# A change to a kernel

A Trainium2 kernel in raw Bass. Each change is traced through the code before it is run; then its result is given, and at the end why.

## The inputs

From the reference program:

~~~python
D_MODEL = 1024
BATCH = 1
SEQ = 512
DEPTH = 2
HEAD_DIM = 64
NSA_Q_HEADS = 6
NSA_KV_HEADS = 2
NSA_HPG = NSA_Q_HEADS // NSA_KV_HEADS
NSA_WIDTH = NSA_Q_HEADS * HEAD_DIM
N_BRANCH = 3
NSA_KV_COLS = N_BRANCH * 2 * NSA_KV_HEADS * HEAD_DIM
CMP_BLOCK = 32
CMP_STRIDE = 16
CMP_HIDDEN = 64
SEL_BLOCK = 64
SEL_TOP_N = 16
WINDOW = 512
FORCE_SCORE = 1.0e4
GLA_HEADS = 6
GLA_DK = 32
GLA_DV = 64
GLA_WIDTH = GLA_HEADS * GLA_DV
GLA_GATE_RANK = 16
GLA_GATE_NORM = 16.0
GLA_CHUNK = 64
POOL_WINDOWS = (2, 4, 8, 16)
POOL_GROUPS = 4
POOL_GROUP = 64
POOL_WIDTH = POOL_GROUPS * POOL_GROUP
MIX_WIDTH = NSA_WIDTH + GLA_WIDTH + POOL_WIDTH
SPLIT_SIZES = (NSA_WIDTH, NSA_KV_COLS, NSA_Q_HEADS * N_BRANCH,
               GLA_HEADS * GLA_DK, GLA_HEADS * GLA_DK, GLA_WIDTH, GLA_GATE_RANK, GLA_WIDTH,
               POOL_WIDTH)
P_IN = sum(SPLIT_SIZES)
D_FF = 4 * D_MODEL
ROPE_THETA = 500000.0
ROPE_DIM = HEAD_DIM // 4
Q_BLOCK = 128
SEL_Q_BLOCK = 32
LN_EPS = 1e-5
NA_QC = 16
def setup_inputs(seed=0):
    out = dict(first_inputs(seed))
    for name, value in second_inputs(seed + 1).items():
        if name != "x":
            out[name + "_2"] = value
    return out
def setup_inputs(seed=0):
    import zlib
    import numpy as np
    out = dict(_drawn_inputs(seed))
    spreads = {}
    factors = {'cmp_pos': 8.815,
     'gla_w_gate2': 2.931,
     'gla_b_gate': 8.0,
     'gla_norm_g': 22.282,
     'pool_scale': 25.904,
     'b_sink_2': 8.0}
    for name, (base, spread) in spreads.items():
        noise = np.random.default_rng([zlib.crc32(name.encode()), seed]).standard_normal(out[name].shape)
        drawn = base * np.exp(spread * noise) if base else spread * noise
        out[name] = __import__('jax').numpy.asarray(drawn.astype(out[name].dtype))
    for name, factor in factors.items():
        out[name] = (out[name] * factor).astype(out[name].dtype)
    return out
~~~

## The kernel

This version passes the check below. Parts that the changes do not touch are left out, as marked.

~~~python
from contextlib import ExitStack, contextmanager
import numpy as np
import concourse.bass as bass
from concourse import mybir
F32 = mybir.dt.float32
F32R = mybir.dt.float32r
ALU = mybir.AluOpType
ACT = mybir.ActivationFunctionType
AX = mybir.AxisListType
P = 128
S = 512
D = 1024
# ... lines 13 to 31 left out
V_N = 222
# ... lines 33 to 80 left out
def together(width, lag=None):
    order = []
    for k in range(DC + (lag or 0)):
        if k < DC:
            order += [(t, k) for t in range(width)]
        if lag is not None and k >= lag:
# ... lines 87 to 98 left out
    at, due = 0, []
# ... lines 100 to 122 left out
def plan_n(order):
    dense = woven(N_PROJ, N_PART, lambda d: False, order, PART_ORDER)
    next(dense)
    at = moved = 0
    def take(n):
# ... lines 128 to 133 left out
        for _ in range(n):
# ... lines 135 to 141 left out
            yield from PLACED.get(at, ())
    yield from take(156)
    for s in range(12):
# ... lines 145 to 164 left out
        for m in LOWERED.get(s, ()):
# ... lines 166 to 239 left out
class Count:
# ... lines 241 to 247 left out
    def at(self, name, back=0, div=1, mult=1):
        v = (self.n.get(name, 0) // div - back) * mult
        for i, per in self.loops:
            k = per.get(name, 0) // div * mult
            if k:
                v = i * k + v
        return v
    def tick(self, name, k=1):
        self.n[name] = self.n.get(name, 0) + k
# ... lines 257 to 266 left out
    def wait(self, sem, k=1):
        self.tick(sem.name, k)
        self.eng.wait_ge(sem, self.at(sem.name))
    @contextmanager
    def loop(self, rounds, **per):
# ... lines 272 to 279 left out
        did = {k: v - start.get(k, 0) for k, v in self.n.items() if v != start.get(k, 0)}
# ... lines 281 to 283 left out
def build(nc, stream, x_t, p_t, small, vecs, tab1, tab_a, tab_b, consts, out):
    n_units = stream.shape[0]
    with ExitStack() as ctx:
        place = [16512]
        def at(name, shape, dt=F32, offset=None):
            size = int(np.prod(shape[1:])) * 4
            if offset is None:
                offset = place[0]
                place[0] += (size + 31) // 32 * 32
            return nc.alloc_sbuf_tensor_at(name, shape, dt, offset=offset)
        def sem(name):
            s = ctx.enter_context(nc.semaphore(name))
            return s
# ... lines 297 to 308 left out
        prod = [at(f"prod{i}", [P, S]) for i in range(2)]
# ... lines 310 to 314 left out
        vec = at("vec", [P, V_N])
# ... lines 316 to 347 left out
        tba = at("tba", [P, A_N], offset=o); o += A_N * 4
        sca = [at(f"sca{i}", [P, 2, 6 * P], offset=o + i * 12 * P * 4) for i in range(2)]; o += 24 * P * 4
        pta = at("pta", [P, 12 * P], offset=o); o += 12 * P * 4
        ao = at("ao", [P, 4, 2, S], F32R, offset=o); o += 4 * 2 * S * 4
        assert o <= mix_at + FF2C * 2 * S * 4
        o = mix_at
        bk = [at(f"bk{i}", [P, S], offset=o + i * S * 4) for i in range(2)]; o += 2 * S * 4
        bq = [at(f"bq{i}", [P, S], offset=o + i * S * 4) for i in range(4)]; o += 4 * S * 4
        bvs = at("bvs", [P, S], offset=o); o += S * 4
        bv = [at(f"bv{i}", [P, QT, P], offset=o + i * QT * P * 4) for i in range(2)]; o += 2 * QT * P * 4
        tbb = at("tbb", [P, B_N], offset=o); o += B_N * 4
        scb = [at(f"scb{i}", [P, 2, 3 * P + 8], offset=o + i * (6 * P + 16) * 4) for i in range(3)]; o += 3 * (6 * P + 16) * 4
        ptb = at("ptb", [P, 6 * P], offset=o); o += 6 * P * 4
        o += (x_at - o) % 512
        bo = at("bo", [P, DC, 2, S], F32R, offset=o); o += DC * 2 * S * 4
        assert o <= mix_at + FF2C * 2 * S * 4
        emb = at("emb", [P, DC, S], offset=mix_at)
        apart_at = [mix_at + 6 * 2 * S * 4, y_at]
        raw_apart = [at(f"raw_apart{i}", [P, UNIT], offset=o) for i, o in enumerate(apart_at)]
        wl_apart = [at(f"wl_apart{i}", [P, UNIT], F32R, offset=o) for i, o in enumerate(apart_at)]
        wh_apart = [at(f"wh_apart{i}", [P, UNIT], F32R, offset=o + UNIT * 4) for i, o in enumerate(apart_at)]
        mx1 = at("mx1", [P, 3, 2, 2])
        nm1 = at("nm1", [P, 3, 2, 2])
        dn1 = at("dn1", [P, 3, 2, 2])
        rd1 = at("rd1", [P, 3, 2, 2])
        mxc = at("mxc", [P, 2, QT])
        dnc = at("dnc", [P, 2, QT])
        mxs = at("mxs", [P, 3, 2, 2])
        nms = at("nms", [P, 3, 2])
        dns = at("dns", [P, 3, 2])
        rdn = at("rdn", [P, 3, 2])
# ... lines 379 to 384 stand in the diff
        apart_in = sem("apart_in")
        hi_done = sem("hi_done")
        split_done = sem("split_done")
        unit_done = sem("unit_done")
        bank_free = [sem(f"bank_free{i}") for i in range(8)]
        relu_done = sem("relu_done")
        mid_hi, mid_ready = sem("mid_hi"), sem("mid_ready")
        sq_done, acc_done = sem("sq_done"), sem("acc_done")
        z_added = sem("z_added")
        gate_made, pair_made = sem("gate_made"), sem("pair_made")
        stat_done, pre_done = sem("stat_done"), sem("pre_done")
        shift_made, shifted, moved_sq, spread_made = (
            sem("shift_made"), sem("shifted"), sem("moved_sq"), sem("spread_made"))
        centred, sq_made, sq_used = sem("centred"), sem("sq_made"), sem("sq_used")
        rstd_ready, normed, affine = sem("rstd_ready"), sem("normed"), sem("affine")
        x_hi, x_ready = sem("x_hi"), sem("x_ready")
        part_made, h_ready = sem("part_made"), sem("h_ready")
        consts_in = sem("consts_in")
        h_in = [sem(f"h_in{i}") for i in range(4)]
        tab_in, sm_in, g2_in, p_in = sem("tab_in"), sem("sm_in"), sem("g2_in"), sem("p_in")
        dve_step, act_step, pool_step = sem("dve_step"), sem("act_step"), sem("pool_step")
        rope_done = sem("rope_done")
        turned, turn_read = sem("turned"), sem("turn_read")
        z_done, gk_act, gk_done = sem("z_done"), sem("gk_act"), sem("gk_done")
        gla_exp, gla_kend = sem("gla_exp"), sem("gla_kend")
        ds_done, st_done = sem("ds_done"), sem("st_done")
        am_done, am_read = sem("am_done"), sem("am_read")
        go_done, go_copied, go_sq, go_stat = sem("go_done"), sem("go_copied"), sem("go_sq"), sem("go_stat")
        go_silu, go_out = sem("go_silu"), sem("go_out")
        mx_hi = sem("mx_hi")
        pooled, pool_mm, pool_read = sem("pooled"), sem("pool_mm"), sem("pool_read")
        cmp_in = sem("cmp_in")
        cmp_mm, cmp_bias, cmp_hid, cmp_out, cmp_ready = (
            sem("cmp_mm"), sem("cmp_bias"), sem("cmp_hid"), sem("cmp_out"), sem("cmp_ready"))
        gate_exp = sem("gate_exp")
        scored, score_read = sem("scored"), sem("score_read")
        max_ready, exp_done, scaled = sem("max_ready"), sem("exp_done"), sem("scaled")
        cmax_ready, cexp_done, cscaled = sem("cmax_ready"), sem("cexp_done"), sem("cscaled")
        blk_turned, blk_read, o_done = sem("blk_turned"), sem("blk_read"), sem("o_done")
        ot_hi, ot_ready = sem("ot_hi"), sem("ot_ready")
        trig_ready, mask_in, rotated = sem("trig_ready"), sem("mask_in"), sem("rotated")
        s_done, s_read, m_ready = sem("s_done"), sem("s_read"), sem("m_ready")
        e_done, p_scaled = sem("e_done"), sem("p_scaled")
        grp_done, grp_read = sem("grp_done"), sem("grp_read")
# ... lines 429 to 434 stand in the diff
            return apart[n == BEHIND_LN] if n in APART else ring[in_ring(n) % 4]
        def raw_of(n):
            return place_of(n, raw, raw_apart)
        def low_of(n):
            return place_of(n, wl, wl_apart)
        def high_of(n):
            return place_of(n, wh, wh_apart)
        SQ_HOMES = {2: prod[0], 3: prod[1], 5: tmp[0], 6: tmp[1], 7: sq[1]}
        def gv_t(rows, t, head):
            return proj[rows, GV + head // 2, t * P + head % 2 * HD:t * P + head % 2 * HD + HD]
        def reads_before(s):
            return s // QT * 18 + (0, 6, 10, 14)[s % QT]
        def key_tile(ch, k):
            return proj[:, ch, k * P:k * P + P]
        def rows(g):
            return slice(g * HD, g * HD + HD)
        def chunk(t):
            return slice(t * P, t * P + P)
        def regrouped(ap):
            return ap.rearrange("p (j c r) -> p r c j", c=4, r=4)
        def grouped(ap):
            return ap.rearrange("p (r c j) -> p r c j", c=4, r=4)
        def ungrouped(ap):
            return ap.rearrange("p (j c r) -> p j c r", c=4, r=4)
        def grouped_src(ap):
            return ap.rearrange("p (r c j) -> p j c r", c=4, r=4)
        def b_home(d):
            kind, i = B_TILES[d][0], int(B_TILES[d][1])
            return bq[i % 4] if kind == "q" else bk[i] if kind == "k" else bvs
        def b_ropes(qc):
            return sum(n[0] != "v" for n in B_TILES[:B_TILES.index(f"q{qc}") + 1])
        def b_scores(s, g):
# ... lines 467 to 469 left out
        def _(sp):
# ... lines 471 to 482 left out
            for k in (0, 1, 2, 6, 3, 4, 7, 5):
                if k < LAST:
                    sp.wait_ge(h_ready, 7 * DC + k + 1)
# ... lines 486 to 490 left out
        def _(pool):
# ... lines 492 to 494 left out
            pool.dma_start(vec[:, :], vecs).then_inc(consts_in, 16)
# ... lines 496 to 498 left out
            def acc_read():
                k = c.n.get("stats", 0)
# ... lines 501 to 503 left out
            def square_sums(direct=1, homes={}):
# ... lines 505 to 507 left out
                for m in range(1, DC - direct):
                    c.wait(sq_done)
                    k = (2 if m == 1 else 1) + (direct - 1 if m == DC - direct - 1 else 0)
                    pool.tensor_tensor(acc[:, :], sq[0][:, :] if m == 1 else acc[:, :],
                                       homes.get(m, sq[m % 2])[:, :], ALU.add).then_inc(acc_done, k)
                    c.wait(acc_done, k)
                c.tick("sq_done", direct)
            def z_sums():
# ... lines 516 to 519 left out
                for m in range(DC - 2):
                    pool.wait_ge(bank_free[homes[m]], used[m])
                    if m:
                        pool.tensor_tensor(acc[:, :], h[:, 0, :] if m == 1 else acc[:, :], h[:, m, :],
                                           ALU.add).then_inc(z_added, 1)
                        c.wait(z_added)
            def moved_sums():
                acc_read()
                def add(m, first):
                    pool.tensor_tensor(acc[:, :], h[:, 0, :] if first else acc[:, :], h[:, m, :], ALU.add).then_inc(z_added, 1)
# ... lines 530 to 532 left out
                for m in range(4):
                    pool.wait_ge(bank_free[homes[m]], used[m])
                    if m:
                        add(m, m == 1)
                c.wait(shift_made)
                c.wait(shifted, DC)
                for m in range(DC - 1):
# ... lines 540 to 542 left out
                    if m:
                        add(m, m == 1)
                        pool.tensor_tensor(rs_in[:, :], sq[0][:, :] if m == 1 else rs_in[:, :], sq[m % 2][:, :],
                                           ALU.add).then_inc(sq_used, 2 if m == 1 else 1)
# ... lines 547 to 552 left out
            def window_sums(k):
# ... lines 554 to 556 left out
                for _ in range(2 + 2 * k):
                    pool.tensor_copy(nxt[:, 0:w], cur[:, 0:w])
                    link(pool.tensor_tensor(nxt[:, w:S], cur[:, w:S], cur[:, 0:S - w], ALU.add))
                    w *= 2
                    res[w] = nxt
                    cur, nxt = nxt, b if nxt is a else a
# ... lines 563 to 569 left out
            def first_mixers(order):
                c.start(banks_first)
                for stage, k in plan_n(order):
                    if stage == "unit" and k < N_PROJ:
                        b = c.next_tile()
                        if k in ROPED:
# ... lines 576 to 580 left out
                            pool.tensor_tensor(ap, ap, rt, ALU.add).then_inc(rope_done, 1)
# ... lines 582 to 584 left out
                    elif stage == "part":
# ... lines 586 to 590 left out
                        if 0 < k < 4:
                            pool.tensor_tensor(acc[:, :], h[:, 0, :] if k == 1 else acc[:, :], h[:, k, :],
                                               ALU.add).then_inc(z_added, 1)
# ... lines 594 to 618 left out
            def rope(ap, sin):
                k = c.n.get("rope", 0)
                rt = prod[k % 2][:, :]
                pool.wait_ge(bank_free[c.b], c.at(f"used{c.b}"))
                link(pool.tensor_tensor(rt, rt, sin, ALU.mult))
                pool.tensor_tensor(ap, ap, rt, ALU.add).then_inc(rotated, 1)
# ... lines 625 to 675 left out
            for k in range(LAST, DC):
                c.wait(y_scaled)
                pool.tensor_tensor(h[:, k, :], h[:, k, :], tmp[k % 2][:, :], ALU.add).then_inc(h_added, 1)
        @block.tensor
        def _(pe):
# ... lines 681 to 691 left out
            def unit(dst, src, chunks, start, stop, ready=None):
                pe.wait_ge(split_done, c.at("unit") + 1)
                for j, kc in enumerate(chunks):
                    if ready is not None:
                        c.wait(ready)
                    mm = piece(dst, c.n.get("unit", 0), kc % 8 * P, src, kc, start and j == 0,
# ... lines 698 to 710 left out
            def abreast(u, t, kc, width, summed=True):
                if t == 0:
                    c.wait(x_hi)
# ... lines 714 to 729 left out
            def first_tiles(order, summed=True, before=None):
                u = c.n["unit"]
                width = max(t for t, _ in order)
                for t, kc in order:
                    if kc == 0:
                        if before is not None:
# ... lines 736 to 745 left out
            def read_all():
                pe.wait_ge(bank_free[c.b], c.at(f"used{c.b}"))
                if c.n.get("pairs", 0):
                    pe.wait_ge(ot_ready, c.n["pairs"])
            def stat(added, n, last, made=None):
                c.wait(added, n)
                pe.matmul(bank[2][:, :], ones[:, :], acc[:, :], start=True, stop=False)
                if made is None:
# ... lines 754 to 766 left out
            def stat_few(first, then):
                c.tick("acc_done", DC - 1)
                for n, src in enumerate(first + [acc] + then):
                    if src is acc:
                        pe.wait_ge(acc_done, c.at("acc_done"))
                        c.tick("sq_done", DC - len(first) - len(then))
                    else:
                        pe.wait_ge(sq_done, c.at("sq_done") + 1 + (DC - len(first) - len(then) if src in first else 0))
                        c.tick("sq_done")
                    mm = pe.matmul(bank[2][:, :], ones[:, :], src[:, :], start=n == 0, stop=n == len(first) + len(then))
# ... lines 777 to 816 left out
            def turn(groups, banks=(4, 5)):
                for g in groups:
                    k, n = c.n.get("turn", 0), len(banks)
# ... lines 820 to 892 left out
            def group_bank1():
                if c.n.get("group1", 0):
# ... lines 895 to 1003 left out
            for layer in range(DEPTH):
                unit0[0] = c.n.get("unit", 0)
# ... lines 1006 to 1121 left out
            def group_bank():
                if c.n.get("group", 0):
# ... lines 1124 to 1268 left out
        def _(act):
            c = Count(act)
            def split(k=1):
                for _ in range(k):
                    n = c.n.get("split", 0)
                    if n < n_units:
# ... lines 1275 to 1279 left out
                        act.activation(high_of(n)[:, :], raw_of(n)[:, :], ACT.Copy).then_inc(hi_done, 1)
# ... lines 1281 to 1286 left out
            def rstd(src, e, dst=rs):
                link(act.activation(dst[:, :], src, ACT.Ln, bias=eps[:, e:e + 1]))
                act.activation(dst[:, :], dst[:, :], ACT.Exp, scale=-0.5).then_inc(rstd_ready, 1)
            def square(k):
                n = c.n.get("sqm", 0)
                if n >= 2:
                    act.wait_ge(sq_used, n - 1)
                act.activation(sq[k % 2][:, :], h[:, k, :], ACT.Square).then_inc(sq_made, 1)
                c.tick("sqm")
            def moved_spread():
                c.wait(stat_done)
                act.activation(tmp[0][:, :], bank[2][:, :], ACT.Square).then_inc(moved_sq, 1)
                c.wait(spread_made)
                rstd(rs[:, :], 0)
                c.tick("sq_used", DC)
                c.tick("centred", DC)
            def layer_norm(g, b, to_x, after=None, wide=False):
                for k in range(DC):
                    c.wait(normed)
                    bias = vec[:, b + k:b + k + 1]
                    if to_x:
                        act.activation(x[:, k, 0, :], prod[k % 2][:, :], ACT.Identity, bias=bias).then_inc(x_hi, 1)
                        c.tick("affine")
                    act.activation(h[:, k, :], prod[k % 2][:, :], ACT.Identity, bias=bias).then_inc(affine, 1)
                    if after is not None:
                        after(k)
                if wide:
                    begin()
            def begin():
                c.wait(unit_done)
                split()
                c.tick("begun")
            def pre_chunk(g, k, ready):
                c.wait(ready)
                act.activation(x[:, k, 0, :], h[:, k, :], ACT.Copy, scale=vec[:, g + k:g + k + 1]).then_inc(x_hi, 1)
                square(k)
            def unit_over():
                if c.n.get("begun", 0):
                    c.n["begun"] -= 1
                else:
                    c.wait(unit_done)
            def pre_rstd():
                begin()
# ... lines 1330 to 1342 stand in the diff
                for k in range(n):
                    c.wait(unit_done)
                    if k < n - 1:
                        split(2 if last and k == n - 2 else 1)
                square_of(bank[c.next_tile()][:, :])
                split()
            def square_of(src, homes={}):
                done, j = divmod(c.n.get("sqs", 0), DC)
                done *= DC - 1
                dst = homes.get(j, sq[j % 2])
                if j < 2:
                    if done:
                        act.wait_ge(acc_done, done)
                elif not homes:
                    act.wait_ge(acc_done, done + max(j - 1, 2))
                elif dst is sq[0] or dst is sq[1]:
                    act.wait_ge(acc_done, done + 2)
                act.activation(dst[:, :], src, ACT.Square).then_inc(sq_done, 1)
                c.tick("sqs")
            def log_exp():
                act.preload_act_table_set("natural_log_exp_and_others")
            for k in range(4):
                act.dma_start(h[:, 2 * k:2 * k + 2, :],
                              x_t[2 * k * P:2 * k * P + 2 * P].rearrange("(c p) t -> p c t", p=P)).then_inc(h_in[k], 16)
            log_exp()
            split()
            act.wait_ge(pool_step, 2)
            for k in range(DC):
                if k % 2 == 0:
                    act.wait_ge(h_in[k // 2], 16)
                act.activation(x[:, k, 0, :], h[:, k, :], ACT.Copy).then_inc(x_hi, 1)
            split(2)
            act.wait_ge(consts_in, 48)
            for layer in range(DEPTH):
                def gate_log(i):
                    w, bg = (128, 64)[i], V_BG + 2 * layer + i
                    c.wait(z_done)
                    link(act.activation(gt[0][0:w, i, :], bank[6 + i][0:w, :], ACT.Abs, bias=vec[0:w, bg:bg + 1]))
                    link(act.activation(gt[0][0:w, i, :], gt[0][0:w, i, :], ACT.Exp, scale=-1.0))
                    act.activation(gt[0][0:w, i, :], gt[0][0:w, i, :], ACT.Ln, bias=1.0).then_inc(gk_act, 1)
                def grow(i):
                    w = (128, 64)[i]
                    c.wait(gk_done)
                    act.activation(gt[2][0:w, i, :], gt[0][0:w, i, :], ACT.Exp, scale=1.0 / 16).then_inc(gla_exp, 1)
                    act.activation(gt[1][0:w, i, :], gt[0][0:w, i, :], ACT.Exp, scale=-1.0 / 16).then_inc(gla_exp, 1)
                def end_exp(i):
                    w = (128, 64)[i]
                    c.wait(gk_done)
                    act.activation(gt[0][0:w, i, :], gt[0][0:w, i, :], ACT.Exp, scale=1.0 / 16).then_inc(gla_exp, 1)
                def silu(k):
                    if k:
                        c.wait(go_out)
                    link(act.activation(prod[0][:, :], proj[:, GO + k, :], ACT.Exp, scale=-1.0))
                    link(act.activation(prod[0][:, :], prod[0][:, :], ACT.Ln, bias=1.0))
                    act.activation(prod[0][:, :], prod[0][:, :], ACT.Exp, scale=-1.0).then_inc(go_silu, 1)
                def exps(s, i):
                    if i == QT:
                        c.wait(cmax_ready)
                        act.activation(scc[:, :, :], scc[:, :, :], ACT.Exp, scale=0.125).then_inc(cexp_done, 1)
# ... lines 1402 to 1405 left out
                    act.activation(sc, sc, ACT.Exp, bias=nm1[:, s % 3, g, b:b + 1], scale=0.125,
                                   accum_out=dn1[:, s % 3, g, b:b + 1]).then_inc(exp_done, 1)
                def copy_blocks(s, k):
# ... lines 1409 to 1412 left out
                    if k < QT:
                        act.activation(pt1[:, k * S:k * S + S], bank[6][:, :], ACT.Copy).then_inc(blk_read, 1)
                    else:
                        act.activation(ptc[:, :], bank[6][:, 0:2 * P], ACT.Copy).then_inc(blk_read, 1)
                c.start(banks_first)
                for stage, k in plan_n(BY_TWO if layer else BY_ONE):
# ... lines 1419 to 1433 left out
                    elif stage == "sigmoid" and k == 0:
                        act.wait_ge(turn_read, c.n["turn"])
                        act.activation(gate_c[:, :, :], gate_c[:, :, :], ACT.Exp, scale=-1.0).then_inc(gate_exp, 1)
                    elif stage == "hidden" and k == 1:
                        c.wait(cmp_bias)
                        act.activation(hid[:, :, 0:N_CMP], sq[1][:, 64:128].rearrange("p (a n) -> p a n", a=2)[:, :, 0:N_CMP],
                                       ACT.Exp, scale=-2.0 * 0.7978845608028654).then_inc(gate_exp, 1)
# ... lines 1441 to 1448 left out
                    elif stage == "pools":
                        for k in range(2):
                            c.wait(pool_mm)
                            ps = V_PS + 2 * layer + k
                            act.activation(proj[:, PU + k, :], bank[6 + k][:, :], ACT.Copy, scale=vec[:, ps:ps + 1]).then_inc(pool_read, 1)
                    elif stage == "values_in":
                        c.tick("group1")
                        act.wait_ge(blk_turned, c.n["group1"])
                        act.activation(vtok[:, :, k, :], bank[6][:, :].rearrange("p (t d) -> p t d", t=QT),
                                       ACT.Copy).then_inc(blk_read, 1)
                    elif stage == "mixed":
# ... lines 1460 to 1463 left out
                        act.activation(x[:, 3 + k, 0, :], proj[:, ch, :], ACT.Copy).then_inc(mx_hi, 1)
# ... lines 1465 to 1468 left out
                    elif stage == "shift":
                        c.tick("group1")
                        act.wait_ge(blk_turned, c.n["group1"])
                        act.activation(tmp[1][:, :], bank[6][:, :], ACT.Copy).then_inc(blk_read, 1)
                    elif stage == "out":
                        act.wait_ge(o_done, 12 * layer + 4 * k + 4)
                        act.activation(x[:, k, 0, :], bank[7][:, :], ACT.Copy).then_inc(ot_hi, 1)
                c.tick("shifted", DC)
                for m in range(DC):
# ... lines 1478 to 1484 left out
                    square(m)
# ... lines 1486 to 1489 left out
                def up4(i, counts=()):
                    for k in range(4):
# ... lines 1492 to 1496 left out
                        act.activation(mid[:, i * 4 + k, 0, :], prod[k % 2][:, :], ACT.Copy).then_inc(mid_hi, 1)
# ... lines 1498 to 1511 left out
                for m in range(DC):
# ... lines 1513 to 1516 left out
                    if m >= 5:
                        act.wait_ge(bank_free[b], c.at(f"used{b}"))
                        square(m)
                    if m < DC - 1:
                        split()
                    if m == 4:
                        for k in range(5):
                            c.wait(shifted)
                            square(k)
                        c.tick("shifted", DC - 5)
                moved_spread()
                layer_norm(V_LN + 32 * layer + 16, V_LN + 32 * layer + 24, layer == 0,
                           None if layer == 0 else lambda k: pre_chunk(V_RMS, k, affine))
            def ffn2(embed=False):
                def two(i, counts=()):
                    for k in range(2):
# ... lines 1533 to 1541 left out
                        act.activation(mid[:, i * 2 + k, 0, :], prod[k][:, :], ACT.Copy).then_inc(mid_hi, 1)
# ... lines 1543 to 1548 left out
                if embed:
                    c.wait(p_in, 16)
                    for k in range(2):
                        act.activation(px[:, k, 0, :], pf[:, k, :], ACT.Copy).then_inc(p_hi, 1)
# ... lines 1553 to 1565 left out
            def out_hi(dst, src, n):
                act.wait_ge(v_done, 4 * (n + 1))
                act.activation(dst, src, ACT.Copy).then_inc(o_hi, 1)
            def exps_a(s):
                act.wait_ge(m_ready, s + 1)
                for g in range(2):
                    sc = sca[s % 2][:, g, :]
                    act.activation(sc, sc, ACT.Exp, bias=nms[:, s % 3, g:g + 1], scale=0.125,
                                   accum_out=dns[:, s % 3, g:g + 1]).then_inc(e_done, 1)
            def mixer_a():
                c.start(banks_mixer)
                for stage, k in plan_a():
# ... lines 1578 to 1584 left out
                    elif stage == "turn":
                        c.tick("group")
                        act.wait_ge(grp_done, c.n["group"])
                        act.activation(av[k // A_TILES % 2][:, :, k % A_TILES - A_QK, :],
                                       bank[6][:, :].rearrange("p (t d) -> p t d", t=QT), ACT.Copy).then_inc(grp_read, 1)
                    elif stage == "exps":
                        exps_a(k)
                    elif stage == "blocks":
                        s, i = k
                        c.tick("group")
                        if i < 2:
# ... lines 1596 to 1598 left out
                            act.activation(pta[:, i * S:i * S + S], bank[6][:, :], ACT.Copy).then_inc(grp_read, 1)
# ... lines 1600 to 1602 left out
            def exps_b(s):
                act.wait_ge(m_ready, 16 + s + 1)
                for g in range(2):
                    sc = scb[s % 3][:, g, (3 - len(b_blocks(s))) * P:3 * P + 1]
                    act.activation(sc, sc, ACT.Exp, bias=nms[:, s % 3, g:g + 1], scale=0.125,
                                   accum_out=dns[:, s % 3, g:g + 1]).then_inc(e_done, 1)
            def mixer_b():
                c.start(banks_mixer)
                for stage, k in plan_b():
                    if stage == "unit":
                        unit_over()
                        if k < len(B_TILES):
                            c.next_tile()
                        split_after(k, AFTER_NORM)
                    elif stage == "part":
                        c.next_tile()
                    elif stage == "turn":
                        c.tick("group")
                        act.wait_ge(grp_done, c.n["group"])
                        act.activation(bv[int(B_TILES[k][1])][:, :, :], bank[6][:, :].rearrange("p (t d) -> p t d", t=QT),
                                       ACT.Copy).then_inc(grp_read, 1)
                    elif stage == "exps":
                        exps_b(k)
                    elif stage == "blocks":
                        s, i = k
                        w = (4 if len(b_blocks(s)) == 2 else 3) * P
                        c.tick("group")
                        act.wait_ge(grp_done, c.n["group"])
                        act.wait_ge(v_done, 16 + s)
                        act.activation(ptb[:, i * w:i * w + w], bank[6][:, 0:w], ACT.Copy).then_inc(grp_read, 1)
                    elif stage == "out":
                        out_hi(bo[:, k, 0, :], bank[7][:, :], 4 + k)
                rest(4)
            for layer in range(DEPTH):
                g = V_RMS + 64 * layer
# ... lines 1638 to 1650 stand in the diff
                    if j < 3:
                        act.wait_ge(emb_made, 6 * layer + 3 * n + j + 1)
                    else:
                        c.wait(unit_done)
                    act.activation(emb[:, 4 * n + j, :], bank[EMB_BANKS[n][j]][:, :], ACT.Copy).then_inc(emb_read, 1)
                    if j == 3:
                        split()
                def embeds(k):
                    for n, j in {0: [(0, 2)], 1: [(0, 3)], 2: [(1, 0), (1, 1)], 3: [(1, 2), (1, 3)]}.get(k, []):
                        emb_out(n, j)
# ... lines 1661 to 1667 stand in the diff
                    b = c.next_tile()
                    if k < DC - 1:
                        split_after(2 + k, AFTER_EMBED)
                    if k == DC - 2:
                        split()
                    act.wait_ge(bank_free[b], c.at(f"used{b}"))
                    act.activation(tmp[k % 2][:, :], tmp[k % 2][:, :], ACT.Sigmoid).then_inc(gate_made, 1)
                    for m in {0: [], DC - 2: [DC - 3, DC - 2], DC - 1: [DC - 1]}.get(k, [k - 1]):
                        c.wait(sig_done)
                        square_of(y[:, m, :])
                    if k == DC - 2:
# ... lines 1679 to 1685 stand in the diff
            act.activation(bank[4][:, :], rs[:, :], ACT.Exp, scale=-0.5).then_inc(rstd_ready, 1)
            act.activation(rs_in[:, :], rs[:, :], ACT.Exp, scale=-0.5).then_inc(rs_copied, 1)
            for k in range(LAST, DC):
                c.wait(y_normed)
                act.activation(tmp[k % 2][:, :], tmp[k % 2][:, :], ACT.Copy, scale=vec[:, g + 56 + k:g + 57 + k]).then_inc(y_scaled, 1)
        @block.vector
        def _(dve):
            c = Count(dve)
            def split(k=1):
                for _ in range(k):
                    n = c.n.get("hi_done", 0)
                    if n < n_units:
                        c.wait(hi_done)
                        dve.tensor_tensor(low_of(n)[:, :], raw_of(n)[:, :], high_of(n)[:, :].bitcast(F32),
                                          ALU.subtract).then_inc(split_done, 1)
            def split_after(d, counts):
                split(counts[d] if d < len(counts) else 1)
            def link(ins):
                ins.then_inc(dve_step, 1)
                c.wait(dve_step)
            def free(ins):
                ins.then_inc(bank_free[c.next_tile()], 1)
            def lo_of(dst, src, hi, done):
                dve.tensor_tensor(dst, src, hi.bitcast(F32), ALU.subtract).then_inc(done, 1)
                c.tick(f"made {done.name}")
            def layer_norm(g, to_x, wide=False):
                def centre(k):
                    dve.tensor_tensor(h[:, k, :], h[:, k, :], bank[2][:, :], ALU.subtract).then_inc(centred, 1)
                c.wait(stat_done)
                c.wait(moved_sq)
                c.wait(sq_used, DC)
                dve.tensor_tensor(rs[:, :], bank[3][:, :], tmp[0][:, :], ALU.subtract).then_inc(spread_made, 1)
# ... lines 1718 to 1721 left out
                def scaled(k):
# ... lines 1723 to 1725 left out
                    dve.scalar_tensor_tensor(prod[k % 2][:, :], h[:, k, :], vec[:, g + k:g + k + 1], rs[:, :],
# ... lines 1727 to 1730 left out
                for k in range(DC):
                    if to_x:
                        c.wait(x_hi)
                        dve.scalar_tensor_tensor(x[:, k, 1, :], prod[k % 2][:, :], vec[:, g + 8 + k:g + 9 + k],
                                                 x[:, k, 0, :].bitcast(F32), ALU.add, ALU.subtract).then_inc(x_ready, 1)
# ... lines 1736 to 1739 left out
                    else:
                        low_part(V_RMS, k)
                    if k + 2 < DC:
                        scaled(k + 2)
                    else:
                        c.wait(affine)
                    if not to_x:
                        add_square(k)
                        if k + 3 < DC:
                            centre(k + 3)
                if wide:
                    c.wait(unit_done)
                    split()
                    c.tick("begun")
            def low_part(g, k):
                c.wait(x_hi)
                dve.scalar_tensor_tensor(x[:, k, 1, :], h[:, k, :], vec[:, g + k:g + k + 1],
                                         x[:, k, 0, :].bitcast(F32), ALU.mult, ALU.subtract).then_inc(x_ready, 1)
                c.tick("made x_ready")
            def add_square(k):
                if k:
                    both = 2 if k == 1 else 1
                    c.wait(sq_made, both)
                    dve.tensor_tensor(acc[:, :], sq[0][:, :] if k == 1 else acc[:, :], sq[k % 2][:, :],
                                      ALU.add).then_inc(sq_used, both)
                    c.wait(sq_used, both)
            def residual(g, pre, then=None):
                c.wait(rstd_ready)
                def part(k):
                    dve.scalar_tensor_tensor(prod[k % 2][:, :], y[:, k, :], vec[:, g + k:g + k + 1], rs[:, :],
                                             ALU.mult, ALU.mult).then_inc(part_made, 1)
                def add(k):
# ... lines 1772 to 1777 stand in the diff
                    low_part(pre, k)
                    if k + 1 < DC:
                        add(k + 1)
                    if k + 2 < DC:
                        part(k + 2)
                    add_square(k)
                    if then is not None:
                        then(k)
                begin()
            def last_residual(g):
                c.wait(rstd_ready)
                def part(k):
                    dve.scalar_tensor_tensor(bank[5 + k % 2][:, :], y[:, k, :], vec[:, g + k:g + k + 1], bank[4][:, :],
                                             ALU.mult, ALU.mult).then_inc(part_made, 1)
                for k in range(LAST):
                    part(k)
                    c.wait(part_made)
                    dve.tensor_tensor(h[:, k, :], h[:, k, :], bank[5 + k % 2][:, :], ALU.add).then_inc(h_ready, 1)
            def unit_over():
                if c.n.get("begun", 0):
                    c.n["begun"] -= 1
                else:
                    c.wait(unit_done)
            def begin():
                c.wait(unit_done)
                split()
                c.tick("begun")
                c.wait(rstd_ready)
            def scale_tile(dst):
                unit_over()
                free(dve.tensor_tensor(dst, bank[c.peek()][:, :], rs_in[:, :], ALU.mult))
            def copy_tile_sq(dst, n, last):
                for k in range(n):
                    c.wait(unit_done)
# ... lines 1812 to 1816 left out
            def turned_into(dst, src, banks=(4, 5)):
                c.wait(turned)
                k = c.n.get("turn", 0)
                dve.tensor_copy(dst, src(bank[banks[k % len(banks)]])).then_inc(turn_read, 1)
                c.tick("turn")
            def gate_sum(layer, i):
# ... lines 1823 to 1827 left out
                link(dve.tensor_scalar(tmp[i][0:w, :], bank[6 + i][0:w, :], vec[0:w, bg:bg + 1], 0.0, ALU.add, ALU.min))
                link(dve.tensor_tensor(tmp[i][0:w, :], tmp[i][0:w, :], gt[0][0:w, i, :], ALU.subtract))
                dve.tensor_tensor_scan(gt[0][0:w, i, :], tb1[0:w, T_RESET:T_RESET + S], tmp[i][0:w, :], 0.0,
                                       ALU.mult, ALU.add).then_inc(gk_done, 1)
            def settled():
                dve.wait_ge(bank_free[c.b], c.at(f"used{c.b}"))
            def decay(i):
# ... lines 1835 to 1838 left out
                link(dve.tensor_copy(prod[1][0:w, i * 8:i * 8 + 8], gt[2][0:w, i, 63::64]))
                link(dve.tensor_tensor(gt[1][0:w, i, :], gt[1][0:w, i, :], proj[0:w, kc, :], ALU.mult))
                b3 = gt[0][0:w, i, :].rearrange("p (n c) -> p n c", c=64)
                link(dve.tensor_copy(prod[0][0:w, 0:8], gt[0][0:w, i, 63::64]))
                last = prod[0][0:w, 0:8].rearrange("p (n o) -> p n o", o=1).broadcast_to([w, 8, 64])
# ... lines 1844 to 1852 left out
            def states():
                link(dve.memset(st_gla[:, 0, :, :], 0.0))
                c.wait(ds_done)
                for n in range(7):
                    for gi, w in enumerate((128, 64)):
                        ins = dve.scalar_tensor_tensor(
                            st_gla[0:w, n + 1, gi, :], st_gla[0:w, n, gi, :], prod[1][0:w, gi * 8 + n:gi * 8 + n + 1],
                            bank[(2, 3, 6, 7)[n % 2 * 2 + gi]][0:w, n // 2 * HD:n // 2 * HD + HD], ALU.mult, ALU.add)
# ... lines 1861 to 1883 left out
            def hidden(k):
                z, u, t = (sq[1][:, i * 64:i * 64 + 64].rearrange("p (a n) -> p a n", a=2) for i in range(3))
                if k == 0:
# ... lines 1887 to 1889 left out
                    for kind in range(2):
                        ins = dve.tensor_scalar(z[:, kind, 0:N_CMP], bank[5][:, kind * 32:kind * 32 + N_CMP],
                                                cmpb[:, kind:kind + 1], None, ALU.add)
                    link(ins)
                    link(dve.tensor_tensor(t[:, :, 0:N_CMP], z[:, :, 0:N_CMP], z[:, :, 0:N_CMP], ALU.mult))
                    link(dve.tensor_scalar(t[:, :, 0:N_CMP], t[:, :, 0:N_CMP], 0.044715, 1.0, ALU.mult, ALU.add))
                    dve.tensor_tensor(u[:, :, 0:N_CMP], t[:, :, 0:N_CMP], z[:, :, 0:N_CMP], ALU.mult).then_inc(cmp_bias, 1)
                if k == 2:
                    dve.memset(hid[:, :, N_CMP:32], 0.0)
                    c.wait(gate_exp)
                    link(dve.tensor_scalar(t[:, :, 0:N_CMP], hid[:, :, 0:N_CMP], 1.0, None, ALU.add))
# ... lines 1901 to 1916 left out
            def read_out(layer, cc):
                c.wait(go_silu)
                link(dve.tensor_tensor(prod[0][:, :], prod[0][:, :], proj[:, GO + cc, :], ALU.mult))
                c.wait(rstd_ready)
                ng = V_NG + 3 * layer + cc
                link(dve.scalar_tensor_tensor(tmp[1][:, :], tmp[0][:, :], vec[:, ng:ng + 1], rs[:, :], ALU.mult, ALU.mult))
                dve.tensor_tensor(proj[:, GO + cc, :], tmp[1][:, :], prod[0][:, :], ALU.mult).then_inc(go_out, 1)
                c.wait(go_out)
            def scores(layer, s):
# ... lines 1926 to 1931 left out
                for b in range(2):
                    for g in range(2):
                        dve.tensor_tensor_reduce(
                            out=sc1[s % 2][:, g, b, 0:n], in0=bank[2 + 2 * b + g][:, 0:n], in1=caus, scale=1.0,
                            scalar=-3.0e38, op0=ALU.add, op1=ALU.max, accum_out=mx1[:, s % 3, g, b:b + 1]).then_inc(score_read, 1)
                        c.wait(score_read)
                dve.tensor_scalar(nm1[:, s % 3, :, :], mx1[:, s % 3, :, :], -0.125, None, ALU.mult).then_inc(max_ready, 1)
                if t == 0:
                    for g in range(2):
                        dve.tensor_tensor(scc[:, g, :], bank[4 + g][:, P:2 * P], tb1[:, T_CMP:T_CMP + P],
                                          ALU.add).then_inc(score_read, 1)
# ... lines 1943 to 1948 left out
            def norm_n(layer, s):
# ... lines 1950 to 1959 left out
                if t == 0:
                    c.wait(cexp_done)
                    four = scc[:, :, :].rearrange("p g (t n) -> p g t n", n=32)
                    link(dve.tensor_reduce(out=dnc[:, :, :], in_=four, axis=AX.X, op=ALU.add))
# ... lines 1964 to 1968 left out
            def turned_chunk(ch, banks=(4,)):
# ... lines 1970 to 1975 left out
                }.get(ch, (proj[:, ch, :], lambda b: b[:, :])), banks)
            split()
            for k in range(DC):
                c.wait(x_hi)
# ... lines 1980 to 1982 left out
            dve.tensor_scalar(nsink[:, :], vec[:, V_SINK:V_SINK + 16], -1.0, None, ALU.mult)
            dve.tensor_scalar(sink8[:, :], vec[:, V_SINK:V_SINK + 16], 8.0, None, ALU.mult)
            for layer in range(DEPTH):
                for j in (1, 5):
                    g = V_RMS + 64 * layer + 8 * j
                    link(dve.tensor_scalar(vec[:, g:g + 8], vec[:, g:g + 8], 0.5, None, ALU.mult))
            for layer in range(DEPTH):
                c.start(banks_first)
                for stage, k in plan_n(BY_TWO if layer else BY_ONE):
# ... lines 1992 to 2005 left out
                    elif stage == "part":
# ... lines 2007 to 2010 left out
                        free(dve.scalar_tensor_tensor(h[:, k, :], h[:, k, :], ALPHA, b[:, :], ALU.mult, ALU.add))
# ... lines 2012 to 2029 left out
                    elif stage == "sigmoid" and k == 1:
                        c.wait(gate_exp)
                        link(dve.tensor_scalar(gate_c[:, :, :], gate_c[:, :, :], 1.0, None, ALU.add))
# ... lines 2033 to 2062 left out
                def square_sum(m):
                    both = 2 if m == 1 else 1
                    dve.wait_ge(sq_made, c.at("sq_made") + m + 1)
                    dve.tensor_tensor(rs_in[:, :], sq[0][:, :] if m == 1 else rs_in[:, :], sq[m % 2][:, :],
                                      ALU.add).then_inc(sq_used, both)
# ... lines 2068 to 2071 left out
                for m in range(DC):
# ... lines 2073 to 2079 left out
                    free(dve.tensor_tensor(h[:, m, :], h[:, m, :], b[:, :], ALU.add))
# ... lines 2081 to 2085 left out
                def up4(i, counts=()):
                    for k in range(4):
# ... lines 2088 to 2090 left out
                        free(dve.tensor_tensor(prod[k % 2][:, :], tmp[k % 2][:, :], b[:, :], ALU.mult))
                        split_after(k, counts)
                        c.wait(mid_hi)
                        lo_of(mid[:, i * 4 + k, 1, :], prod[k % 2][:, :], mid[:, i * 4 + k, 0, :], mid_ready)
# ... lines 2095 to 2100 left out
                with c.loop(2, hi_done=8, unit_done=8, **TILES4) as i:
                    for k in range(4):
# ... lines 2103 to 2107 left out
                        free(dve.scalar_tensor_tensor(hm, hm, ALPHA, b[:, :], ALU.mult, ALU.add))
# ... lines 2109 to 2112 left out
                for m in range(DC):
# ... lines 2114 to 2117 left out
                    free(dve.tensor_tensor(h[:, m, :], h[:, m, :], b[:, :], ALU.add))
                    split()
                    if m == 4:
                        c.wait(shift_made)
                        settled()
                        for k in range(DC):
                            dve.scalar_tensor_tensor(h[:, k, :], bank[2][:, :], -2.0, h[:, k, :],
                                                     ALU.mult, ALU.add).then_inc(shifted, 1)
                        c.wait(shifted, DC)
                layer_norm(V_LN + 32 * layer + 16, layer == 0)
            def ffn2(embed=False):
                def two(i, counts=()):
                    for k in range(2):
                        scale_tile(tmp[k][:, :])
                        split_after(2 * k, counts)
                        scale_tile(prod[k][:, :])
# ... lines 2134 to 2136 left out
                        dve.tensor_tensor(prod[k][:, :], tmp[k][:, :], prod[k][:, :], ALU.mult).then_inc(pair_made, 1)
                        c.wait(mid_hi)
                        lo_of(mid[:, i * 2 + k, 1, :], prod[k][:, :], mid[:, i * 2 + k, 0, :], mid_ready)
# ... lines 2140 to 2155 left out
            def roped(dst, src, cos, view):
                k = c.n.get("roped", 0)
                if k >= 2:
                    dve.wait_ge(rotated, k - 1)
                dve.stream_shuffle(view(prod[k % 2][:, :]), src, SWAP)
                free(dve.tensor_tensor(dst, src, cos, ALU.mult))
                c.tick("roped")
            def roped_whole(dst, src):
                k = c.n.get("roped", 0)
                dve.wait_ge(rotated, k)
                rt = prod[k % 2][:, :]
# ... lines 2167 to 2170 left out
                dve.tensor_tensor(dst, dst, rt, ALU.add).then_inc(rotated, 1)
# ... lines 2172 to 2176 left out
            def rest(n_units):
                for m in range(DC):
# ... lines 2179 to 2182 left out
                    free(dve.tensor_tensor(y[:, m, :], bank[c.peek()][:, :], y[:, m, :], ALU.add))
# ... lines 2184 to 2189 left out
            def masked(dst, src, mask, mx_):
                dve.tensor_tensor_reduce(out=dst, in0=src, in1=mask, scale=1.0, scalar=-3.0e38, op0=ALU.add,
# ... lines 2192 to 2485 left out
~~~

## The check

Each version is built for the chip and then run in the instruction-level simulator with its race detector on. The run must end, and the outputs must be finite and agree with the reference within bounds. A version can fail by a data race, a semaphore race, a deadlock, NaN or inf, wrong values, a read of memory that it has not written, or a refusal by the build. The simulator fills memory that was never written with NaN and refuses most reads of bytes that still belong to an earlier tile.

## Change 1, to the kernel above

~~~diff
--- before.py
+++ after.py
@@ -379,6 +379,7 @@
         nsink = at("nsink", [P, 16])
         sink8 = at("sink8", [P, 16])
         eps = at("eps", [P, 2])
+        scaled_h = at("scaled_h", [P, S])
         assert place[0] <= 229368, place[0]
         bank = [ctx.enter_context(nc.psum_tensor(f"bank{i}", [P, S], F32)) for i in range(8)]
         raw_in = [sem(f"raw_in{i}") for i in range(4)]
@@ -429,6 +430,7 @@
         v_done, o_hi, o_lo, part_done = sem("v_done"), sem("o_hi"), sem("o_lo"), sem("part_done")
         p_hi, p_ready, emb_made, emb_read = sem("p_hi"), sem("p_ready"), sem("emb_made"), sem("emb_read")
         sig_done = sem("sig_done")
+        input_scaled = sem("input_scaled")
         rs_copied, y_scaled, y_normed, h_added = sem("rs_copied"), sem("y_scaled"), sem("y_normed"), sem("h_added")
         out_done = sem("out_done")
         def place_of(n, ring, apart):
@@ -1330,13 +1332,19 @@
                 c.tick("sq_used", DC)
                 c.wait(pre_done)
                 rstd(bank[3][:, :], 1, rs_in)
-            def rms_pre(g, then=None):
+            def rms_pre(g, then=None, direct=True):
                 for k in range(DC):
-                    pre_chunk(g, k, h_ready)
+                    if k == 0 and direct:
+                        c.wait(h_ready)
+                        square(k)
+                    else:
+                        pre_chunk(g, k, h_ready)
                     if then is not None:
                         then(k)
                 pre_rstd()
-            def rms_post():
+            def rms_post(g=None):
+                if g is not None:
+                    act.activation(scaled_h[:, :], h[:, 0, :], ACT.Copy, scale=vec[:, g:g + 1]).then_inc(input_scaled, 1)
                 c.wait(stat_done)
                 rstd(bank[2][:, :], 1)
             def tile_square(n, last):
@@ -1638,13 +1646,13 @@
                 if layer == 0:
                     pre_rstd()
                 ffn2()
-                rms_post()
+                rms_post(g + 16)
                 rms_pre(g + 16)
                 if layer == 0:
                     mixer_a()
                 else:
                     mixer_b()
-                rms_post()
+                rms_post(g + 32)
                 rms_pre(g + 32)
                 ffn2(True)
                 def emb_out(n, j):
@@ -1661,7 +1669,7 @@
                 emb_out(0, 0)
                 rms_post()
                 emb_out(0, 1)
-                rms_pre(g + 48, embeds)
+                rms_pre(g + 48, embeds, False)
                 c.start(banks_embed)
                 for k in range(DC):
                     unit_over()
@@ -1679,7 +1687,7 @@
                         split()
                 log_exp()
                 if layer < DEPTH - 1:
-                    rms_post()
+                    rms_post(g + 64)
                     rms_pre(g + 64)
             c.wait(stat_done)
             link(act.activation(rs[:, :], bank[2][:, :], ACT.Ln, bias=eps[:, 1:2]))
@@ -1772,6 +1780,11 @@
                     c.wait(part_made)
                     dve.tensor_tensor(h[:, k, :], h[:, k, :], prod[k % 2][:, :], ALU.add).then_inc(h_ready, 1)
                 part(0)
+                if then is None:
+                    c.wait(input_scaled)
+                    dve.wait_ge(part_made, c.n.get("part_made", 0) + 1)
+                    dve.scalar_tensor_tensor(x[:, 0, 0, :], prod[0][:, :], vec[:, pre:pre + 1], scaled_h[:, :],
+                                             ALU.mult, ALU.add).then_inc(x_hi, 1)
                 add(0)
                 part(1)
                 for k in range(DC):
~~~

### Trace

1. The hunks, in order.
   - New SBUF tile `scaled_h` [P, S] F32, 2048 bytes per partition, before the `place[0] <= 229368` assertion.
   - New semaphore `input_scaled`.
   - ACT `rms_pre`: for k = 0 with `direct`, it waits `h_ready` and squares, with no write of x[:, 0, 0, :] and no `x_hi` increment.
   - ACT `rms_post(g)`: copies h[:, 0, :] times vec[:, g] into `scaled_h` and increments `input_scaled`.
   - Calls: `rms_post(g + 16)`, `rms_post(g + 32)` and `rms_post(g + 64)` gain an argument. The embed `rms_pre` gets `False`.
   - DVE `residual`: when `then is None`, it waits `input_scaled` and `part_made`, then writes x[:, 0, 0, :] from prod[0], vec and `scaled_h`, incrementing `x_hi`.

2. Space. The tile adds 2048 bytes. The other allocations are partly left out, so the total cannot be formed. The semaphore count rises by one, and nothing printed shows it near the limit.

3. Values of the new operand. Before the change, x_hi[0] = (h + part) * pre. Now DVE computes prod[0] * pre + h * pre, with prod[0] from `part(0)` and `scaled_h` holding h[:, 0, :] * vec[:, g]. The same column is used: ACT passes g + 16, g + 32, g + 64 and `rms_pre` has the same numbers. The low part subtracts whatever high part was stored from h * pre, so a different last-bit rounding is absorbed. The halved vec columns are j = 1 and j = 5, which are g + 8 and g + 40, and none of these is used here. The values agree if the bytes are ready.

4. Legality. `scalar_tensor_tensor` takes two SBUF tensors and a [P, 1] SBUF scalar, all starting at partition 0, and writes an F32R tile. `low_part` already writes F32R x from this instruction type. This is legal.

5. Is `scaled_h` written before it is read, and is h[:, 0, :] still the old value? ACT reads h[:, 0, :], then increments `input_scaled`. DVE waits for that before the new instruction and therefore before `add(0)`, which overwrites h[:, 0, :]. The read on ACT precedes the write on DVE. A rewrite of `scaled_h` in the next `rms_post` follows ACT's `h_ready` wait on `add(0)`, queued on DVE after the reader; the queue is strict FIFO. That place holds.

6. Is x[:, 0, 0, :] free for DVE to write? `c.wait(rstd_ready)` heads `residual`, and ACT reaches that increment only after `stat_done` from the PE. The PE's earlier matmuls reading x lie before its statistic in program order, and the Trainium skill's TensorE page says matmuls complete in program order. The write is later than those reads.

7. Can two producers of `x_hi` meet one wait? With a base count X, DVE brings it to X + 1. ACT's first increment is for k = 1, after `h_ready` reaches its second value. That value comes from `add(1)`, which DVE issues after `low_part(pre, 0)`, whose `c.wait(x_hi)` needs X + 1. So DVE's increment is seen before ACT's can be made. Total per pass is 1 + 7 = 8, as before. No semaphore race here, and no circular wait: `add(0)` does not wait on ACT's k = 0 work beyond `input_scaled`.

8. `part_made`. After `part(0)`, the new line waits for n + 1 without a tick, and `add(0)` then waits for n + 1 with the tick. Both are met by `part(0)`, since `part(1)` is issued only after `add(0)`. The new instruction's read of prod[0] is covered.

9. What did the old `x_hi` wait carry for k = 0? `low_part(pre, 0)` runs `c.wait(x_hi)` and then reads h[:, 0, :], x[:, 0, 0, :] and vec. Before the change, ACT's `x_hi` increment came after `c.wait(h_ready)`, so the chain was `add(0)` writes h[:, 0, :], `h_ready`, ACT, `x_hi`, `low_part`. This chain also proved completion of `add(0)` to DVE itself.

10. The new DVE sequence for k = 0 is:
   - `part(0)`, `part_made` n + 1
   - new instruction, `x_hi` X + 1
   - `add(0)`: waits `part_made` n + 1, writes h[:, 0, :], `h_ready` H + 1
   - `part(1)`: no wait, writes prod[1], `part_made` n + 2
   - `low_part(pre, 0)`: waits `x_hi` X + 1, reads h[:, 0, :]
   
   The wait for X + 1 is met by the instruction before `add(0)`. DVE does not wait on `h_ready`, and the `part_made` n + 2 wait is in `add(1)`, after `low_part(pre, 0)`. Does any other wait fall between? The printed lines have none: `add(0)`, `part(1)` and the loop head are adjacent.

11. Does DVE queue order close the read? The Trainium skill's VectorE page says the DRAIN does not make a same-engine read-after-write safe, and that the vendor's compiler also needs a semaphore there. It also says one intervening op removed the stale read in measurement, and `part(1)` is such an op. That bears on the silicon value, not on an ordering a race detector accepts. This kernel also puts explicit own-engine waits on dependent pairs: `link`, `settled` with `bank_free`, and `c.wait(sq_used, both)` after each accumulation. So the write of h[:, 0, :] by `add(0)` and its read by `low_part(pre, 0)` have no semaphore between them.

12. Middle and last trips. For k = 1, ACT still runs `pre_chunk(g, 1, h_ready)`, so `x_hi` X + 2 follows `add(1)`, and `low_part(pre, 1)` is covered. k = 7 is the same. For k = 0, ACT's `square(0)` reads h after its `h_ready` wait, and that is ordered. Embed keeps the old chain on ACT through `False`; the DVE calls that choose `then` are left out.

13. Weighing. Space and the omitted call sites are unformed risks. The uncovered pair in step 10 occurs at the first direct residual, on every schedule, and no printed line orders it. The likely first result is a report of a data race on h[:, 0, :] within DVE; correct values are possible if the detector counts queue order with an intervening op.

Verdict before the run: it fails with a data race (chance of passing: 12 in 100).

### Result

The version failed with a data race.

~~~text
RaceCondition: Single-core race (core 0)
READ(h_49) without proper synchronization with prior op WRITE(h_49) which is DVE instruction #1414, but this READ is only synchronized with DVE instructions through #1413.
Prior Instruction I-21811 : DVE TensorTensor wait:S[part_made]>=1 out=[dt.float32@h_49_set:[[4096, 128], [1, 512]]] in=[dt.float32@h_49_set:[[4096, 128], [1, 512]], dt.float32@prod0_70_set:[[512, 128], [1, 512]]] op=AluOpType.add  update:S[h_ready]++1
Current Instruction I-21814 : DVE TensorScalarPtr wait:S[x_hi]>=41 out=[dt.float32r@x_50_set+512:[[8192, 128], [1, 512]]] in=[dt.float32@h_49_set:[[4096, 128], [1, 512]], dt.float32@vec_77_set+80:[[222, 128], [1, 1]], dt.float32@x_50_set:[[8192, 128], [1, 512]]] op0=AluOpType.mult reverse0=False op1=AluOpType.subtract reverse1=False apply_transpose=False is_tensor_scalar_addr=False is_scalar_tensor_tensor=True is_tensor_tensor_scan=False negate_second_output=False  update:S[x_ready]++1
~~~

## Trying a fix

Steps 10 and 11 found this fault. DVE #1414 is `add(0)`, the write of h_49 that raises `h_ready`; the `low_part(pre, 0)` read waits for `x_hi` >= 41, which reaches only #1413. The repair supplies DVE's own wait for that `h_ready` increment.

~~~diff
--- before.py
+++ after.py
@@ -1788,4 +1788,7 @@
                 add(0)
                 part(1)
+                if then is None:
+                    dve.wait_ge(h_ready, c.n.get("made h_ready", 0) + 1)
+                c.tick("made h_ready", DC)
                 for k in range(DC):
                     low_part(pre, k)
~~~

The wait names the increment made by `add(0)`, and `add(1)` is queued behind it, so neither a deadlock nor a semaphore race arises from it. Every residual, the embed one included, advances the counter by DC, which agrees with the `7 * DC` in the SP wait. Later chunks keep the ACT chain. The remaining risk is a second fault behind the first, such as the earlier write of x or the space and calls in left-out lines; a pass is likely. Chance of passing: 82 in 100.

The patched version passed the check.

The run confirms that the added `h_ready` wait removes the race, and that no second fault hid behind it in the simulator; the patched version was not run on a chip. The patch cures the fault. The wait covers exactly the write that the read needs, so it adds no excess order: the old chain also held `low_part(pre, 0)` behind `add(0)`. The whole change is kept. The embed residual needs only the counter tick, provided that its DVE call passes `then`; that call is in left-out lines, and the passing run fits this.

## Why change 1 failed

The rule behind the message is that a same-engine read on DVE needs a wait that covers the write, or an explicit drain, and queue order alone does not count. Before the change that path went through ACT, whose `x_hi` increment for k = 0 came after its `c.wait(h_ready)`.

On a chip, the VectorE page says that DRAIN does not make such a read safe, but that one intervening DVE op removed the stale read when measured. `part(1)` intervenes, so likely only the checker objects.

The trace in hindsight. The forecast was right. Steps 9 and 10 decided the case, and the message settles the doubt in step 13: the detector gives no credit for queue order with `part(1)` between.

Step 5 closed the rewrite of `scaled_h` with "the queue is strict FIFO". Another closure is that ACT's k = 1 `h_ready` wait needs `add(1)`, issued behind `low_part(pre, 0)`, whose `x_hi` wait needs the reader finished. Step 6 rested on PE lines that are left out; the patched version's run reported nothing there. Step 2 left space unformed; the build went through.

To carry over. When the producer of a semaphore increment moves to another engine or to an earlier point, list every read and write that the old increment proved complete, including the waiting engine's own, and check that each later conflicting access is still ordered after it by a wait, direct or through another engine, or by an explicit drain.
